# A change to a kernel

A Trainium2 kernel in raw Bass. Each change is traced through the code before it is run; then its result is given, and at the end why.

## The inputs

From the reference program:

~~~python
D_MODEL = 1024
BATCH = 1
SEQ = 512
DEPTH = 2
N_MIXERS = 2
N_HGRN_LAYERS = (DEPTH + 1) // 2
N_ATTN_LAYERS = DEPTH // 2
HGRN_EXPAND = 128
HGRN_HEADS = D_MODEL // HGRN_EXPAND
HGRN_KEY_DIM = HGRN_EXPAND
HGRN_VAL_DIM = D_MODEL // HGRN_HEADS
HGRN_QK_WIDTH = HGRN_HEADS * HGRN_KEY_DIM
HGRN_V_WIDTH = HGRN_HEADS * HGRN_VAL_DIM
HGRN_IN_WIDTH = 2 * HGRN_QK_WIDTH + 2 * HGRN_V_WIDTH
HGRN_CHUNK = 64
ATTN_HEAD_DIM = 128
DILATED_GROUPS = ((128, 1), (512, 4), (2048, 16))
HEADS_PER_GROUP = 4
N_GROUPS = len(DILATED_GROUPS)
ATTN_HEADS = HEADS_PER_GROUP * N_GROUPS
ATTN_WIDTH = ATTN_HEADS * ATTN_HEAD_DIM
ROPE_THETA = 10000.0
D_FF = ((8 * D_MODEL // 3 + 255) // 256) * 256
NORM_EPS = 1e-6
DEPTH_2 = 1
D_RNN = D_MODEL
RG_HEADS = 4
RG_BLOCK = D_RNN // RG_HEADS
RG_C = 8.0
CONV4_WIDTH = 4
D_CONV = D_MODEL
CONV3_WIDTH = 3
D_FF_2 = ((8 * D_MODEL + 3 * 256 - 1) // (3 * 256)) * 256
PLE_DIM = 256
EPS = 1e-6
W_IN = sum(IN_SPLITS)
_drawn_inputs = setup_inputs
def setup_inputs(seed=0):
    out = dict(first_inputs(seed))
    for name, value in second_inputs(seed + 1).items():
        if name != "x":
            out[name + "_2"] = value
    return out
def setup_inputs(seed=0):
    import zlib
    import numpy as np
    out = dict(_drawn_inputs(seed))
    spreads = {}
    factors = {'hgrn_out_norm': 3.08,
     'b_rg_r_2': 61.482,
     'b_rg_i_2': 32.893,
     'g_ple_2': 7.301,
     'norm_ffn': 3.586,
     'attn_w_qkv': 3.229,
     'attn_w_out': 3.226}
    for name, (base, spread) in spreads.items():
        noise = np.random.default_rng([zlib.crc32(name.encode()), seed]).standard_normal(out[name].shape)
        drawn = base * np.exp(spread * noise) if base else spread * noise
        out[name] = __import__('jax').numpy.asarray(drawn.astype(out[name].dtype))
    for name, factor in factors.items():
        out[name] = (out[name] * factor).astype(out[name].dtype)
    return out
~~~

## The kernel

This version passes the check below. Parts that the changes do not touch are left out, as marked.

~~~python
from contextlib import ExitStack
import itertools
import numpy as np
import concourse.bass as bass
from concourse import mybir
F32 = mybir.dt.float32
F32R = mybir.dt.float32r
U8 = mybir.dt.uint8
ALU = mybir.AluOpType
# ... lines 10 to 15 stand in the diff
DFF = 2816
FT = DFF // P
TT = S // P
HG = 8
AH = 12
# ... lines 21 to 25 left out
CUT = 32
# ... lines 27 to 41 left out
def panel_plan():
    at, first = 0, {}
    for name, n in (("f", 4), ("q", 4), ("i", 4), ("g", 4), ("hgrn_out", 4),
# ... lines 45 to 48 left out
                    ("up2", FT), ("down2", 12), ("ple", 1), ("gate", 4)):
# ... lines 50 to 53 left out
def group_plan():
    at, first = 0, {}
    for name, n in (("f", 4), ("q", 4), ("i", 4), ("g", 4), ("hgrn_out", 4),
# ... lines 57 to 60 left out
                    ("up2", FT), ("down2", 4), ("ple", 4), ("gate", 4)):
# ... lines 62 to 64 left out
SQ0 = [KC * m for m in range(5)] + [KC * (m + 1) for m in range(5, 8)]
GAIN = [V_NORM + KC * m for m in range(5)] + [V_NORM + KC * (m + 1) for m in range(5, 8)]
TWIN = 4
OUT_SPLIT = 6
WARM = 10
def splits_before(m):
    return m - 1 + (m > TWIN)
PAN = panel_plan()
GRP = group_plan()
# ... lines 74 to 96 left out
        self.eng, self.sem, self.base, self.k, self.i, self.per = eng, sem, 0, 0, None, 0
# ... lines 98 to 117 left out
def build(nc, wall, x_t, p_t, vecs_d, ident_d, cs_d, lmask_d, amask_d, sel_d, out_t):
    with ExitStack() as ctx:
# ... lines 120 to 122 left out
        def sem(name):
            return ctx.enter_context(nc.semaphore(name))
# ... lines 125 to 128 left out
        sq = sb("sq", [P, 2, S])
        region = {"un": (nc.sbuf_base + 31) // 32 * 32, "sq": (nc.sbuf_base + 31) // 32 * 32 - 2 * UNIT}
        un = sb("un", [P, 2, S])
        ssq = sb("ssq", [P, S])
        region["ssq2"] = (nc.sbuf_base + 31) // 32 * 32
        ssq2 = sb("ssq2", [P, S])
# ... lines 135 to 137 left out
        ones_r = sb("ones_r", [P, P], F32R)
        ones = ones_r[:].bitcast(F32)
# ... lines 140 to 151 left out
        k_endt, state = (t[:, 0:3 * P].rearrange("p (c d) -> p c d", d=P) for t in (ssq, ssq2))
# ... lines 153 to 159 left out
        u_hi = place("u_hi", "u", 0, [P, KC, S], F32R)
        u_lo = place("u_lo", "u", KC, [P, KC, S], F32R)
# ... lines 162 to 171 left out
        gate = place("gate", "a", 36, [P, 4, S])
# ... lines 173 to 189 left out
        av_moved = [place(f"av_moved{n}", *(("un", n - 2) if n // 2 else ("a", 42 + n)), [P, S]) for n in range(TT)]
# ... lines 191 to 203 left out
        m_lo = place("m_lo", "a", 16, [P, KC, S], F32R)
        asq = place("asq", "a", 40, [P, 2, S])
        gel = place("gel", "a", 42, [P, 2, S])
        side = place("side", "a", 0, [P, KC, S])
        sgate = place("sgate", "a", 8, [P, KC, S])
# ... lines 209 to 214 stand in the diff
        MS = PB[4]
        def pair(g):
            return PB[2 * (g % 2)], PB[2 * (g % 2) + 1]
        def token_bank(n_th, t):
# ... lines 219 to 231 left out
        waits_apart = sem("waits_apart")
        act_chain = sem("act_chain")
        dve_chain = sem("dve_chain")
        masks_ready = sem("masks_ready")
# ... lines 236 to 241 stand in the diff
        columns_done = sem("columns_done")
        columns_scaled = sem("columns_scaled")
        rstd_ready = sem("rstd_ready")
        gains_joined = sem("gains_joined")
# ... lines 246 to 255 left out
        u_ready = sem("u_ready")
# ... lines 257 to 340 left out
        sgate_ready = sem("sgate_ready")
        gate_done = sem("gate_done")
        side_done = sem("side_done")
        gained = sem("gained")
        last_part = sem("last_part")
        rstd_out = sem("rstd_out")
        out_ready = sem("out_ready")
        out_ready_pool = sem("out_ready_pool")
        def wait_apart(eng, s, value):
            eng.wait_ge(s, value)
            eng.sem_inc(waits_apart, 1)
        def vec(first, j):
            return vecs[:, first + j:first + j + 1]
        def vec_i(first, i, step, s):
            return vecs[:, bass.ds(i * step + (first + s), 1)]
        def span_of(l):
# ... lines 357 to 434 left out
        def lrow(g):
            return ssq[0:GH, :] if g == 2 else sq[0:GH, g, :]
# ... lines 437 to 447 left out
        def qk_banks(g, t):
            return (PB[6], PB[7]) if (g, t) == (0, 2) else (PB[0], PB[1]) if (g, t) == (0, 3) else pair(GRP[f"a{g}"] + t)
# ... lines 450 to 453 left out
        def part_bank(t, c):
            return PB[5 + c] if t else pair(GRP["gate"] + 3)[c]
# ... lines 456 to 463 left out
        def _(sp):
# ... lines 465 to 509 left out
            sp.dma_start(un[:], p_t.rearrange("(k p) s -> p k s", p=P)).then_inc(p_loaded, 16)
# ... lines 511 to 525 left out
        def _(pool):
# ... lines 527 to 577 left out
            def head_lower(hd):
                pool.wait_ge(osq_upper, hd + 1)
                nc.gpsimd.tensor_tensor(sum_lo[1][:], sq[:, hd % 2, :], sum_hi[1][:].bitcast(F32), ALU.subtract)\
# ... lines 581 to 583 left out
            for n, (a, b) in enumerate(FIRST_PIECES):
                for p in range(2):
                    pool.wait_ge(first_hi, 2 * n + p + 1)
                    c = slice(a * HALF, b * HALF)
                    nc.gpsimd.tensor_tensor(first_wlo[p][:, c], first_raw[p][:, c], first_whi[p][:, c].bitcast(F32),
                                            ALU.subtract).then_inc(first_lo, 1)
# ... lines 590 to 596 left out
            for p in range(PAIRS):
# ... lines 598 to 614 left out
                elif p < PAIRS - 1:
# ... lines 616 to 631 left out
                else:
                    for l in range(1, STEPS):
# ... lines 634 to 638 left out
                        elif l == 6:
# ... lines 640 to 651 left out
        def _(act):
            ch = Chain(act, act_chain)
            def af(out, in_, func, **k):
                return nc.scalar.activation(out, in_, func, **k)
            def conv(p, i=None, step=2):
# ... lines 657 to 664 left out
                af(w_hi[:, s, :], raw[:, s, :], ACT.Copy).then_inc(hi_ready, 1)
            def squares(m, j):
# ... lines 667 to 669 left out
                for a in range(2 if m == TWIN else 1):
                    n = SQ0[m] + (2 * j + a if m == TWIN else j)
                    if n >= 2:
                        act.wait_ge(sum_added, n - 1)
                    k = {"scale": vec(GAIN[m], j)} if a else {}
                    af(sq[:, n % 2, :], h[:, j, :], ACT.Square, **k).then_inc(sq_ready, 1)
            def gain_of(m, j):
                return vec(GAIN[m] + (KC if m == TWIN else 0), j)
            def upper(m, j):
                if m == 0:
                    if j:
                        act.wait_ge(x_loaded[j // 2], 16)
                else:
                    act.wait_ge(h_ready, KC * (m - 1 if m <= TWIN else m) + j + 1)
# ... lines 684 to 693 stand in the diff
                    ch.link(af(rstd2[:], MS[:], ACT.Ln, bias=eps[:, 0:1], scale=1.0 / DM))
                    af(rstd2[:], rstd2[:], ACT.Exp, scale=-0.5).then_inc(r4_ready, 1)
                    act.wait_ge(t5_ready, 1)
                    ch.link(af(rstd[:], sq[:, 0, :], ACT.Ln, bias=eps[:, 0:1], scale=1.0 / DM))
                    af(rstd[:], rstd[:], ACT.Exp, scale=-0.5).then_inc(r5_ready, 1)
# ... lines 699 to 706 left out
            def column_scale():
                act.wait_ge(columns_done, 1)
                bank = PB[5][:, 0:2 * TT * CUT].rearrange("p (k c) -> p k c", c=CUT)
                af(rcol[:], bank[:, :, 0], ACT.Copy).then_inc(columns_scaled, 1)
                act.wait_ge(columns_scaled, 1)
            def residual(p0, per, m, ahead=False):
                for q in range(4):
# ... lines 714 to 717 left out
                    for j in (2 * q, 2 * q + 1):
                        upper(m, j)
                    if not (ahead and q < 2):
                        conv(p0 + per * (q + 1) + 1)
# ... lines 722 to 727 stand in the diff
                    conv(PAN[f"up{f}"] + s + 2)
                    if s == 0:
                        norm_scale(m)
                    act.wait_ge(sgin_ready, FT * f + s + 1)
                    af(sq[:, s, :], sq[:, s, :], ACT.Silu).then_inc(sg_ready, 1)
                with act.Fori(0, FT // 2 - 1) as i:
                    for s in range(2):
                        conv(PAN[f"up{f}"] + s + 4, i)
                        act.wait_ge(sgin_ready, i * 2 + (FT * f + s + 3))
                        af(sq[:, s, :], sq[:, s, :], ACT.Silu).then_inc(sg_ready, 1)
# ... lines 738 to 740 left out
            ch.link(af(eps[:], ones[:, 0:1], ACT.Copy, scale=EPS))
# ... lines 742 to 745 left out
            for n, (a, b) in enumerate(FIRST_PIECES):
                for j in range(a, b):
                    upper(0, j)
                for p in range(2):
                    act.wait_ge(first_loaded[p][n], 16)
                    af(first_whi[p][:, a * HALF:b * HALF], first_raw[p][:, a * HALF:b * HALF], ACT.Copy)\
# ... lines 752 to 771 left out
            def gates(p):
                act.wait_ge(gin_ready, p + 1)
                t = gate[:, 2 * p % 4:2 * p % 4 + 2, :]
# ... lines 775 to 777 left out
            def by_tokens(p0, g, n_th, col, tile):
                conv(p0 + 2)
                for t in range(TT):
# ... lines 781 to 784 left out
                    ins = af(tile(t), token_bank(n_th, t)[:], ACT.Copy, scale=rcol[:, col + t:col + t + 1])
# ... lines 786 to 790 left out
            def keys_by_token(hd):
# ... lines 792 to 794 left out
                af(keys_turned(hd), key_bank(hd)[:, 0:3 * P].rearrange("p (c d) -> p c d", d=P), ACT.Copy)\
                    .then_inc(ket_ready, 1)
            def head_squares(hd):
# ... lines 798 to 800 left out
                af(sq[:, hd % 2, :], tail_bank(hd)[:], ACT.Square).then_inc(osq_ready, 1)
# ... lines 802 to 804 left out
                af(sum_hi[1][:], sq[:, hd % 2, :], ACT.Copy).then_inc(osq_upper, 1)
# ... lines 806 to 813 left out
            def tail(hd, step):
                if step == 0:
                    keys_by_token(hd)
                elif step == 2:
                    head_squares(hd)
            def head_upper(hd):
                act.wait_ge(o_made, hd - (HG - 2) + 1)
                af(o_hi[:, hd, :], root_bank(hd)[:], ACT.Copy).then_inc(ohi_made, 1)
# ... lines 822 to 878 left out
            def halves(g, t):
                for c in range(2):
                    bank = qk_banks(g, t)[c]
                    act.wait_ge(qk_ready, 4 * g + t)
                    af(rot[0:64, c, :], bank[64:128, :], ACT.Copy)
                    af(rot[64:128, c, :], bank[0:64, :], ACT.Copy).then_inc(rot_ready, 1)
            def values(g, c):
# ... lines 886 to 890 left out
                if (g, c) == (0, TT - 1):
                    act.wait_ge(group_free, GRP["a1"] + 1)
# ... lines 893 to 903 left out
                if c == TT - 1:
                    act.wait_ge(group_free, GRP[f"v{g}" if g else "a1"] + (4 if g else 2))
# ... lines 906 to 910 left out
            def weighted_upper(hd):
                act.wait_ge(prod_ready, hd + 1)
                af(ao_hi[:, hd, :], factor_bank(hd)[:], ACT.Copy).then_inc(aohi_ready, 1)
# ... lines 914 to 955 left out
            for g in range(3):
                act.wait_ge(fac_made, g + 1)
                af(fac[0:GH, g, :], erow[:, g, :], ACT.Copy).then_inc(fac_upper, 1)
# ... lines 959 to 978 left out
            norm_scale(TWIN)
            for t in range(4):
# ... lines 981 to 987 left out
                for j in (2 * t, 2 * t + 1):
                    act.wait_ge(x4_made, j + 1)
                    af(x4_hi[:, j, :], x4[:, j, :], ACT.Copy).then_inc(x4_upper, 1)
# ... lines 991 to 993 left out
            act.wait_ge(group_free, GRP["rg"] + 2)
            for s in range(2):
                for q in range(4):
# ... lines 997 to 1000 left out
                    for c in range(2):
# ... lines 1002 to 1004 left out
                        else:
                            if j >= 2:
                                act.wait_ge(xi_ready, j - 1)
                            af(un[:, c, :], rg_banks(q)[c][:], ACT.Sigmoid, bias=vec(V_BI, j)).then_inc(ig_ready, 1)
# ... lines 1009 to 1020 left out
            for j in range(KC):
# ... lines 1022 to 1024 left out
                af(sq[:, s, :], rr[:, j, :], ACT.Tanh, scale=spl[:, 0, j:j + 1]).then_inc(decay_ready, 1)
# ... lines 1026 to 1029 left out
                af(un[:, s, :], un[:, s, :], ACT.Tanh, scale=0.5).then_inc(sgc_ready, 1)
# ... lines 1031 to 1035 left out
            for j in range(KC):
# ... lines 1037 to 1040 left out
                af(sq[:, s, :], sq[:, s, :], ACT.Gelu_apprx_tanh).then_inc(gel_ready, 1)
                af(un[:, s, :], un[:, s, :], ACT.Tanh, scale=0.5).then_inc(gel_ready, 1)
# ... lines 1043 to 1045 left out
                af(m_hi[:, j, :], un[:, s, :], ACT.Copy, scale=0.5).then_inc(mhi_ready, 1)
            residual(PAN["rg_out"], 1, 5)
            ffn(2, 5)
            for q in range(4):
                if q < 3:
                    act.wait_ge(side_done, q + 1)
                else:
                    act.wait_ge(panel_done, PAN["ple"] + 1)
                for c in range(2):
                    ins = af(side[:, 2 * q + c, :], ple_banks(q)[c][:], ACT.Copy)
# ... lines 1056 to 1062 stand in the diff
            nc.scalar.preload_act_table_set("exp_and_others")
            for q in range(3):
                if q < 2:
                    conv(PAN["gate"] + q + 2)
                for c in range(2):
# ... lines 1068 to 1105 left out
        def _(dve):
# ... lines 1107 to 1109 left out
            def lower(m, j):
                dve.wait_ge(uhi_ready, KC * m + j + 1)
                stt(u_lo[:, j, :], h[:, j, :], vec(GAIN[m] + (KC if m == TWIN else 0), j), u_hi[:, j, :].bitcast(F32),
                    ALU.mult, ALU.subtract).then_inc(u_ready, 1)
            def sums(m, j):
                for a in range(2 if m == TWIN else 1):
                    n = SQ0[m] + (2 * j + a if m == TWIN else j)
                    total = ssq2 if a else ssq
                    dve.wait_ge(sq_ready, n + 1)
                    if j == 0:
                        ins = cp(total[:], sq[:, n % 2, :])
                    else:
                        dve.wait_ge(sum_added, n)
                        ins = tt(total[:], total[:], sq[:, n % 2, :], ALU.add)
                    ins.then_inc(sum_added, 1)
            def residual(p0, g0, per, r, m):
                for q in range(4):
                    dve.wait_ge(panel_done, p0 + per * (q + 1))
                    for c in range(2):
                        j = 2 * q + c
                        tt(h[:, j, :], h[:, j, :], pair(g0 + q)[c][:], ALU.add).then_inc(h_ready, 1)
                    dve.wait_ge(h_ready, KC * r + 2 * q + 2)
                    dve.sem_inc(group_free, 1)
                    for c in range(2):
                        lower(m, 2 * q + c)
# ... lines 1135 to 1145 stand in the diff
                dve.wait_ge(ready, before + 2)
                dve.sem_inc(group_free, 1)
            def ffn(f, r, m):
                dve.wait_ge(rstd_ready, m + 1)
                with dve.Fori(0, FT // 2) as i:
                    ch.enter(i, 4)
                    for s in range(2):
                        g = GRP[f"up{f}"] + s
                        dve.wait_ge(panel_done, i * 2 + (PAN[f"up{f}"] + s + 1))
                        tt(sq[:, s, :], pair(g)[0][:], rstd[:], ALU.mult).then_inc(sgin_ready, 1)
                        tt(un[:, s, :], pair(g)[1][:], rstd[:], ALU.mult).then_inc(group_free, 1)
                        dve.wait_ge(group_free, i * 2 + (g + 3))
                        dve.wait_ge(sg_ready, i * 2 + (FT * f + s + 1))
                        ch.link(tt(un[:, s, :], un[:, s, :], sq[:, s, :], ALU.mult))
                        ch.link(cp(act_hi[:, i * 2 + s, :], un[:, s, :]))
                        tt(act_lo[:, i * 2 + s, :], un[:, s, :], act_hi[:, i * 2 + s, :].bitcast(F32),
                           ALU.subtract).then_inc(act_ready, 1)
                ch.leave(FT // 2)
                if f == 2:
                    dve.wait_ge(p_loaded, 16)
                    ch.link(cp(p_hi[:], un[:]))
                    tt(p_lo[:], un[:], p_hi[:].bitcast(F32), ALU.subtract).then_inc(pf_ready, 1)
                residual(PAN[f"down{f}"], GRP[f"down{f}"], 3, r, m + 1)
            dve.wait_ge(vecs_loaded, 16)
            def first_sums(j):
                total = PB[6][:]
                dve.wait_ge(sq_ready, j + 1)
                if j == 1:
                    tt(total, first_sq[:, 0, :], first_sq[:, 1, :], ALU.add).then_inc(sum_added, 2)
                elif j:
                    dve.wait_ge(sum_added, j)
                    tt(total if j < KC - 1 else ssq[:], total, first_sq[:, j, :], ALU.add).then_inc(sum_added, 1)
# ... lines 1178 to 1183 left out
            for k in range(3):
                ins = tt(lb[:, k, :], row[k], lb[:, 3, :], ALU.subtract)
# ... lines 1186 to 1193 left out
            twin = vecs[:, GAIN[TWIN] + KC:GAIN[TWIN] + 2 * KC]
            tt(twin, vecs[:, GAIN[TWIN]:GAIN[TWIN] + KC], twin, ALU.mult).then_inc(gains_joined, 1)
            dve.wait_ge(lb_exp, 1)
            ch.link(tt(lb[:, 3, :], lb[:, 0, :], lb[:, 1, :], ALU.add))
            ch.link(tt(lb[:, 3, :], lb[:, 3, :], lb[:, 2, :], ALU.add))
            ch.link(nc.vector.reciprocal(lb[:, 4, :], lb[:, 3, :]))
            ch.link(tt(lb[:, 0, :], lb[:, 0, :], lb[:, 4, :], ALU.mult))
            ch.link(ts(lb[:, 1, :], lb[:, 0, :], -1.0, 1.0, ALU.mult, ALU.add))
# ... lines 1202 to 1214 left out
            def forgets(p):
                dve.wait_ge(fsig_ready, p + 1)
                for a in range(2):
                    t = forget[:, a * S:(a + 1) * S]
                    ins = ts(t, t, lb[:, 1, 2 * p + a:2 * p + a + 1], lb[:, 0, 2 * p + a:2 * p + a + 1], ALU.mult, ALU.add)
                ins.then_inc(forget_ready, 1)
            def keys(p):
# ... lines 1222 to 1224 left out
                ts(key[p % 2][:], forget[:], -1.0, 1.0, ALU.mult, ALU.add).then_inc(key_ready, 1)
# ... lines 1226 to 1260 left out
            def take_products(p):
                dve.wait_ge(lev_done, 2 * STEPS * p + 2)
                for b in range(P // CUT):
                    at = slice(CUT * b, CUT * (b + 1))
                    bank = PB[5][at, 0:2 * TT * CUT].rearrange("p (n c) -> p n c", c=CUT)
# ... lines 1266 to 1269 left out
            def take_level(p, l):
# ... lines 1271 to 1282 left out
                bank = level_bank(l)[:].rearrange("p (a n c) -> p a n c", a=2 * TT, c=span_of(l))
                nc.vector.copy_predicated(later_half(scores_of_pair[p % 2][:], l), level_mask(l), bank)\
                    .then_inc(lev_free, 2)
            def chunk_states(hd):
                bank, to = tail_bank(hd), states_of(hd)
# ... lines 1288 to 1304 left out
            def head_normed(hd):
# ... lines 1306 to 1310 left out
                tt(o_lo[:, hd, :], out, o_hi[:, hd, :].bitcast(F32), ALU.subtract).then_inc(oh_ready, 1)
            def last_squares_lower(hd):
                dve.wait_ge(osq_upper, hd + 1)
                tt(sum_lo[1][:], sq[:, hd % 2, :], sum_hi[1][:].bitcast(F32), ALU.subtract).then_inc(osq_split, 1)
            def last_made(hd):
# ... lines 1316 to 1318 left out
                tt(out, out, gate[:, hd % 4, :], ALU.mult).then_inc(o_made, 1)
            def last_lower(hd):
                dve.wait_ge(ohi_made, hd - (HG - 2) + 1)
                tt(o_lo[:, hd, :], root_bank(hd)[:], o_hi[:, hd, :].bitcast(F32), ALU.subtract).then_inc(oh_ready, 1)
# ... lines 1323 to 1441 left out
            def rotate(g, t):
                for c in range(2):
                    j = (t // 2) * AH + GH * g + 2 * (t % 2) + c
                    dve.wait_ge(rot_ready, 2 * (4 * g + t) + c + 1)
                    bank = qk_banks(g, t)[c][:]
# ... lines 1447 to 1457 left out
            def maxima(hd):
# ... lines 1459 to 1461 left out
                bank = score_bank(hd)[:].rearrange("p (n c) -> p n c", c=P)
                if hd >= 2 * GH:
                    ch.settle()
                    s_h = blocks_of(hd).rearrange("p (n c) -> p n c", c=CUT)
                    bank = score_bank(hd)[:, 0:TT * CUT].rearrange("p (n c) -> p n c", c=CUT)
# ... lines 1467 to 1565 left out
            def weighted(hd):
                dve.wait_ge(fac_done, hd + 1)
                dve.wait_ge(oraw_ready, hd + 1)
                bank = factor_bank(hd)[:]
                tt(bank, o_raw[:, hd, :], bank, ALU.mult).then_inc(prod_ready, 1)
# ... lines 1571 to 1582 left out
            tt(sq[:, 0, :], sq[:, 0, :], PB[5][:], ALU.mult).then_inc(t5_ready, 1)
# ... lines 1584 to 1609 left out
            def x4_lower(t):
                for j in (2 * t, 2 * t + 1):
                    dve.wait_ge(x4_upper, j + 1)
                    tt(x4_lo[:, j, :], x4[:, j, :], x4_hi[:, j, :].bitcast(F32), ALU.subtract).then_inc(x4_ready, 1)
# ... lines 1614 to 1620 left out
            for j in range(KC):
# ... lines 1622 to 1625 left out
                stt(h[:, j, :], h[:, j, :], vec(GAIN[TWIN], j), rstd2[:], ALU.mult, ALU.mult).then_inc(h_ready, 1)
# ... lines 1627 to 1632 left out
            for j in range(KC):
                dve.wait_ge(ig_ready, j + 1)
                tt(x4[:, j, :], x4[:, j, :], un[:, j % 2, :], ALU.mult).then_inc(xi_ready, 1)
# ... lines 1636 to 1642 left out
            for j in range(KC):
                s, g = j % 2, GRP["bg"] + j
                dve.wait_ge(decay_ready, 3 * j + 3)
                stt(m2[:, j, :], asq[:, s, :], 1.0, sq[:, s, :], ALU.add, ALU.mult).then_inc(m2_ready, 1)
                dve.wait_ge(panel_done, PAN["bg"] + j + 1)
                tt(un[:, s, :], pair(g)[1][:], rstd[:], ALU.mult).then_inc(bin_ready, 1)
# ... lines 1649 to 1655 left out
            for j in range(KC):
                s, g = j % 2, GRP["yg"] + j
                dve.wait_ge(panel_done, PAN["yg"] + j + 1)
                tt(sq[:, s, :], pair(g)[0][:], rstd[:], ALU.mult).then_inc(yin_ready, 1)
                tt(un[:, s, :], pair(g)[1][:], rstd[:], ALU.mult).then_inc(yin_ready, 1)
# ... lines 1661 to 1667 left out
                tt(un[:, s, :], un[:, s, :], cc[:, j, :], ALU.add).then_inc(merged_ready, 1)
# ... lines 1669 to 1674 left out
            def gated(j, n, cut):
# ... lines 1676 to 1678 left out
                stt(h[:, j, cut], x, 0.5, h[:, j, cut], ALU.mult, ALU.add).then_inc(h_ready, 1)
            def last_gain(j, n, cut):
                dve.wait_ge(sq_ready, SQ0[7] + n + 1)
                ts(h[:, j, cut], h[:, j, cut], vec(GAIN[7], j), None, ALU.mult).then_inc(gained, 1)
            dve.wait_ge(rstd_ready, 7)
            for q in range(3):
                g = GRP["gate"] + q
                dve.wait_ge(panel_done, PAN["gate"] + q + 1)
# ... lines 1687 to 1689 left out
                if q == 0:
                    dve.wait_ge(group_free, GRP["gate"] + 2)
# ... lines 1692 to 1694 left out
                for j in (2 * q, 2 * q + 1):
                    dve.wait_ge(sq_ready, SQ0[7] + j + 1)
                    if j == 0:
                        ins = cp(ssq[:], sq8[:, j, :])
                    else:
                        dve.wait_ge(sum_added, SQ0[7] + j)
                        ins = tt(ssq[:], ssq[:], sq8[:, j, :], ALU.add)
                    ins.then_inc(sum_added, 1)
# ... lines 1703 to 1739 left out
        def _(pe):
            def mm(out, lhsT, rhs, start=True, stop=True):
                return nc.tensor.matmul(out, lhsT, rhs, start=start, stop=stop, skip_group_check=True)
            def at(c, i, step):
                return c if i is None else i * step + c
            def panel(p, g, x_hi, x_lo, i=None, pstep=2, gstep=2, ks=tuple(range(KC)), first=True, last=True,
                      inputs=None, m=None, banks=None, norm_at=None, late=False, beside=None, free=None):
                s, nk = p % 2, len(ks)
                banks = banks or pair(g)
                w = [t[:, s, :].rearrange("p (k c) -> p k c", c=HALF) for t in (w_hi, w_lo)]
                pe.wait_ge(hi_ready, at(p + 1, i, pstep))
                if first and free:
                    pe.wait_ge(*free)
                elif first:
                    pe.wait_ge(group_free, at(g + 1, i, gstep))
                if late:
                    ks, last_k, last = ks[:-1], ks[-1], False
                for n, k in enumerate(ks):
                    if m is not None and n == nk // 2 and norm_at is None:
                        norm(m)
                    if beside is not None:
                        beside(n)
                    if inputs is not None:
                        pe.wait_ge(inputs[0], inputs[1] + k + 1)
                    for c in range(2):
                        mm(banks[c][:], w[0][:, n, c * P:(c + 1) * P], x_hi[:, k, :], first and n == 0, False)
                        mm(banks[c][:], w[0][:, n, c * P:(c + 1) * P], x_lo[:, k, :], False, False)
                if norm_at is not None:
                    norm(m)
                if beside is not None:
                    beside(nk)
                pe.wait_ge(lo_ready, at(p + 1, i, pstep))
                for c in range(2):
                    for n, k in enumerate(ks):
                        ins = mm(banks[c][:], w[1][:, n, c * P:(c + 1) * P], x_hi[:, k, :], False,
                                 last and n == nk - 1)
                if late:
                    pe.wait_ge(inputs[0], inputs[1] + last_k + 1)
                    for c in range(2):
                        for a, (v, x) in enumerate(((w[0], x_hi), (w[0], x_lo), (w[1], x_hi))):
                            ins = mm(banks[c][:], v[:, nk - 1, c * P:(c + 1) * P], x[:, last_k, :], False, a == 2)
                ins.then_inc(panel_done, 1)
            def first_panels():
                w = [[t.rearrange("p (k c) -> p k c", c=HALF) for t in (first_whi[p], first_wlo[p])] for p in range(2)]
                def products(a, k, x):
                    for p in range(2):
                        if k in FIRST_CUTS and x is not u_lo:
                            pe.wait_ge((first_hi, first_lo)[a], 2 * FIRST_CUTS.index(k) + p + 1)
                        for c in range(2):
                            ins = mm(pair(p)[c][:], w[p][a][:, k, c * P:(c + 1) * P], x[:, k, :],
                                     k == 0 and a == 0 and x is u_hi, k == KC - 1 and a == 1)
# ... lines 1791 to 1793 left out
                for k in range(KC):
                    pe.wait_ge(uhi_ready, k + 1)
                    products(0, k, u_hi)
                    pe.wait_ge(u_ready, k + 1)
                    products(0, k, u_lo)
                    if k == KC - 1:
                        norm(0)
                    products(1, k, u_hi)
            def project(name, n, x_hi, x_lo, m=None):
                first = 0
                if m is not None:
                    first = 2
                    panel(PAN[name], GRP[name], x_hi, x_lo, inputs=(u_ready, KC * m))
                    panel(PAN[name] + 1, GRP[name] + 1, x_hi, x_lo, m=m)
                if n - first <= 2:
                    for t in range(first, n):
                        panel(PAN[name] + t, GRP[name] + t, x_hi, x_lo)
                else:
                    with pe.Fori(0, (n - first) // 2) as i:
                        for s in range(2):
                            panel(PAN[name] + first + s, GRP[name] + first + s, x_hi, x_lo, i)
            def residual(name, x_hi, x_lo, cuts, inputs, late=False):
                per = len(cuts) - 1
                with pe.Fori(0, 2) as i:
                    for s in range(2):
                        for t in range(per):
                            panel(PAN[name] + per * s + t, GRP[name] + s, x_hi, x_lo, i, 2 * per, 2,
                                  tuple(range(cuts[t], cuts[t + 1])), t == 0, t == per - 1,
                                  inputs if s == 0 else None, late=late and s == 0)
            def by_tokens(p0, g, n_th, tile_of, beside=None):
                for s in range(2):
# ... lines 1825 to 1828 left out
                    for t in range(TT):
                        if s == 0 and t % 2 == 0 and n_th == 2:
                            pe.wait_ge(qk_ready, 2 + t // 2)
                        elif s == 0 and t % 2 == 0 and (n_th or t):
                            pe.wait_ge(group_free, g + t // 2 + 1)
                        for n in range(4):
                            k = 4 * s + n
                            for a, (x, v) in enumerate(((u_hi, w[0]), (u_lo, w[0]), (u_hi, w[1]))):
                                ins = mm(token_bank(n_th, t)[:], tile_of(x[:, k, :], t), v[:, n, :], k == 0 and a == 0,
# ... lines 1838 to 1840 left out
                        elif s:
                            ins.then_inc(tok_done, 1)
                        if beside:
                            beside(s, t)
            def norm(m):
# ... lines 1846 to 1853 stand in the diff
                if m == 0:
                    for t in range(TT):
                        ins = mm(PB[5][:, t:t + 1], near(ssq, t), ones[:, 0:1])
                ins.then_inc(ms_ready, 1)
            def token_columns():
# ... lines 1859 to 1864 left out
            def last_sum(t):
                pe.wait_ge(sum_added, SQ0[7] + 6)
                mm(sum_bank(t)[:, tokens(t)], ones[:], ssq[:, tokens(t)], True, False)
                for c in range(2):
                    pe.wait_ge(sq_ready, SQ0[7] + 6 + 2 * t + c + 1)
                    ins = mm(sum_bank(t)[:, tokens(t)], ones[:], sq8[:, 6 + c, tokens(t)], False, c == 1)
                ins.then_inc(ms_ready, 1)
            def last_gates(p, g):
                w = [t[:, p % 2, :].rearrange("p (k c) -> p k c", c=HALF) for t in (w_hi, w_lo)]
                def part(t, c, k, v, x, first, last):
                    return mm(part_bank(t, c)[:, tokens(t)], v[:, k, c * P:(c + 1) * P], x[:, k, tokens(t)], first, last)
                pe.wait_ge(hi_ready, p + 1)
                pe.wait_ge(group_free, g + 1)
                for c in range(2):
                    for k in range(KC):
                        part(0, c, k, w[0], u_hi, k == 0, False)
                        part(0, c, k, w[0], u_lo, False, False)
                pe.wait_ge(lo_ready, p + 1)
                for c in range(2):
                    for k in range(KC):
                        ins = part(0, c, k, w[1], u_hi, False, k == KC - 1)
                    ins.then_inc(last_part, 1)
                for c in range(2):
                    for k in range(KC):
                        part(1, c, k, w[0], u_hi, k == 0, False)
                        part(1, c, k, w[0], u_lo, False, False)
                        ins = part(1, c, k, w[1], u_hi, False, k == KC - 1)
# ... lines 1892 to 1898 left out
            def ffn(f, m):
                project(f"up{f}", FT, u_hi, u_lo, m)
# ... lines 1901 to 1903 left out
            for n in range(WARM):
                ins = mm(near(PB[5], n % TT), ones[:], ones[:])
# ... lines 1906 to 1908 left out
            def k_step(n, k, x_hi, x_lo):
# ... lines 1910 to 1914 left out
                for c in range(2):
                    for a, (v, x) in enumerate(((w[0], x_hi), (w[0], x_lo), (w[1], x_hi))):
                        ins = mm(pair(n)[c][:], v[:, k, c * P:(c + 1) * P], x[:, k, :], k == 0 and a == 0,
# ... lines 1918 to 1924 left out
            def early_late(bank, k, q, m, b, col):
                early, late = slice(2 * m * b, 2 * m * b + m), slice(2 * m * b + m, 2 * m * (b + 1))
                return mm(bank[early, col + m * b:col + m * (b + 1)], k[:, early], q[:, late])
            def early_late_beside(l, k, q, c):
                m = span_of(l)
                for b in range(P // (2 * m)):
                    early, late = slice(2 * m * b, 2 * m * b + m), slice(2 * m * b + m, 2 * m * (b + 1))
                    ins = mm(level_bank(l)[beside_rows(m, b, c % 2), c // 2 * m:(c // 2 + 1) * m], k[:, early], q[:, late])
                return ins
            def level(p, l, a):
# ... lines 1935 to 1943 left out
                elif a == 0 and not later:
# ... lines 1945 to 1949 left out
                if a == 0:
                    if l == 0 and p:
                        pe.wait_ge(lev_free, 2 * STEPS * p)
                    elif l > 1:
# ... lines 1954 to 1987 left out
            def outputs(hd):
# ... lines 1989 to 1991 left out
                bank = tail_bank(hd)
# ... lines 1993 to 1998 left out
            def mean_squares(hd):
# ... lines 2000 to 2003 left out
                mm(root_bank(hd)[:], ones_r[:], sum_lo[1][:], False, True).then_inc(oms_done, 1)
# ... lines 2005 to 2080 left out
            def weigh(hd):
                g, c = hd // GH, (hd % GH) * P
                bank = weigh_bank(hd)
# ... lines 2084 to 2102 left out
            def factor(hd):
# ... lines 2104 to 2108 left out
                mm(factor_bank(hd)[:], sel_r[:, hd % GH, :], fac[:, hd // GH, :]).then_inc(fac_done, 1)
# ... lines 2110 to 2125 left out
            for t in range(4):
                panel(PAN["a2"] + t, GRP["a2"] + t, u_hi, u_lo, beside=beside_a2 if t == 1 else None)
                turn(t + 3)
                score(t + 4)
            def beside_v1(s, t):
# ... lines 2131 to 2134 left out
                elif (s, t) == (1, 2):
                    score(10)
                    score(11)
                elif (s, t) == (1, 3):
# ... lines 2139 to 2141 left out
            def beside_v2(s, t):
# ... lines 2143 to 2146 left out
                elif (s, t) == (0, 3):
                    pe.wait_ge(lrow_ready, 3)
                elif (s, t) == (1, 0):
                    for hd in (4, 5, 6, 7):
                        weigh(hd)
                elif (s, t) == (1, 1):
# ... lines 2153 to 2155 left out
                elif (s, t) == (1, 2):
                    factor(2)
                    factor(3)
                elif (s, t) == (1, 3):
                    factor(4)
                    factor(5)
            by_tokens(PAN["v1"], GRP["v1"], 3, far, beside_v1)
            by_tokens(PAN["v2"], GRP["v2"], 4, far, beside_v2)
            p, g, cuts = PAN["attn_out"], GRP["attn_out"], (range(0, 6), range(6, AH))
            def beside_first(n):
                if n == 3:
                    factor(6)
                    factor(7)
                    pe.wait_ge(group_free, GRP["attn_out"] + 2)
                    weigh(8)
                    weigh(9)
                elif n in (4, 5):
# ... lines 2173 to 2177 left out
            panel(p, g, ao_hi, ao_lo, ks=cuts[0], last=False, inputs=(ao_ready, 0), beside=beside_first)
            factor(8)
            factor(9)
            panel(p + 1, g, ao_hi, ao_lo, ks=cuts[1], first=False, inputs=(ao_ready, 0), beside=beside_second)
            for q in range(1, 4):
                for t in range(2):
                    panel(p + 2 * q + t, g + q, ao_hi, ao_lo, ks=cuts[t], first=t == 0, last=t == 1)
            ffn(1, 3)
            for t in range(4):
                if t == 3:
                    pe.wait_ge(t5_ready, 1)
                panel(PAN["rx"] + t, GRP["rx"] + min(t, 1), u_hi, u_lo, banks=rx_banks(t), m=TWIN if t == 1 else None,
                      inputs=None if t else (u_ready, KC * TWIN))
            project("cx", KC, u_hi, u_lo)
            for s in range(2):
# ... lines 2193 to 2195 left out
                for q in range(4):
                    g = GRP["rg"] + 4 * s + q
                    pe.wait_ge(group_free, g - 1)
                    pe.wait_ge(x4_ready, 2 * q + 2)
                    for c in range(2):
                        for n in range(2):
                            k = 2 * q + n
                            for a, (v, x) in enumerate(((w[0], x4_hi), (w[0], x4_lo), (w[1], x4_hi))):
                                ins = mm(rg_banks(q)[c][:], v[:, k, c * P:(c + 1) * P], x[:, k, :],
                                         n == 0 and a == 0, n == 1 and a == 2)
                    ins.then_inc(gate_done if q < 3 else panel_done, 1)
            project("bg", KC, u_hi, u_lo)
            project("yg", KC, u_hi, u_lo)
# ... lines 2209 to 2214 left out
            for q in range(4):
                if q != 2:
                    pe.wait_ge(group_free, GRP["ple"] + q + 1)
                for c in range(2):
                    j = 2 * q + c
                    for k in range(2):
                        for a, (v, x) in enumerate(((w[0], p_hi), (w[0], p_lo), (w[1], p_hi))):
# ... lines 2222 to 2229 stand in the diff
            last_gates(PAN["gate"] + 3, GRP["gate"] + 3)
            for _ in range(9):
                mm(part_bank(0, 0)[:, 0:P], ones[:], ones[:])
            last_sum(1)
def _tiles(v):
# ... lines 2235 to 2291 left out
    return np.eye(P, dtype=np.float32), cs.astype(np.float32), lmask, amask.astype(np.float32), sel
def kernel(**inputs):
    import concourse.bacc as _bacc
    from concourse.bass_utils import run_bass_kernel_spmd as _run
    i = {k: np.asarray(v) for k, v in inputs.items()}
# ... lines 2297 to 2309 left out
~~~

## The check

Each version is built for the chip and then run in the instruction-level simulator with its race detector on. The run must end, and the outputs must be finite and agree with the reference within bounds. A version can fail by a data race, a semaphore race, a deadlock, NaN or inf, wrong values, a read of memory that it has not written, or a refusal by the build. The simulator fills memory that was never written with NaN and refuses most reads of bytes that still belong to an earlier tile.

## Change 1, to the kernel above

~~~diff
--- before.py
+++ after.py
@@ -10,6 +10,7 @@
 ACT = mybir.ActivationFunctionType
 AX_X = mybir.AxisListType.X
 P = 128
+HP = P // 2
 S = 512
 DM = 1024
 KC = DM // P
@@ -209,6 +210,7 @@
         sq8 = place("sq8", "a", 16, [P, KC, S])
         sum_hi = [place(f"sum_hi{a}", where, 0, [P, S], F32R) for a, where in enumerate(("sq", "un"))]
         sum_lo = [place(f"sum_lo{a}", where, 1, [P, S], F32R) for a, where in enumerate(("sq", "un"))]
+        sum_turn = [t[:, 1, :] for t in (sq, un)]
         p_hi = place("p_hi", "ssq2", 0, [P, 2, S], F32R)
         p_lo = place("p_lo", "un", 0, [P, 2, S], F32R)
         PB = [ctx.enter_context(nc.psum_tensor(f"bank{i}", [P, S], F32)) for i in range(8)]
@@ -236,6 +238,8 @@
         h_ready = sem("h_ready")
         sq_ready = sem("sq_ready")
         sum_added = sem("sum_added")
+        sum_turned = sem("sum_turned")
+        sum_folded = sem("sum_folded")
         sum_upper = sem("sum_upper")
         sum_split = sem("sum_split")
         ms_ready = sem("ms_ready")
@@ -684,10 +688,14 @@
                 if m == TWIN and j == 0:
                     act.wait_ge(gains_joined, 1)
                 af(u_hi[:, j, :], h[:, j, :], ACT.Copy, scale=gain_of(m, j)).then_inc(uhi_ready, 1)
+            def turned_sums(m):
+                for a in range(2 if m == TWIN else 1):
+                    act.wait_ge(sum_added, SQ0[m] + (2 * KC - 1 + a if m == TWIN else KC))
+                    af(sum_turn[a][0:HP, :], (ssq2 if a else ssq)[HP:P, :], ACT.Copy).then_inc(sum_turned, 1)
             def upper_sums(m):
                 for a in range(2 if m == TWIN else 1):
-                    act.wait_ge(sum_added, SQ0[m] + (2 * KC - 1 + a if m == TWIN else KC))
-                    af(sum_hi[a][:], (ssq2 if a else ssq)[:], ACT.Copy).then_inc(sum_upper, 1)
+                    act.wait_ge(sum_folded, splits_before(m) + a + 1)
+                    af(sum_hi[a][0:HP, :], (ssq2 if a else ssq)[0:HP, :], ACT.Copy).then_inc(sum_upper, 1)
             def norm_scale(m):
                 act.wait_ge(ms_ready, m + 1)
                 if m == TWIN:
@@ -722,6 +730,7 @@
                     for j in (2 * q, 2 * q + 1):
                         squares(m, j)
                 if m < 6:
+                    turned_sums(m)
                     upper_sums(m)
             def ffn(f, m):
                 for s in range(2):
@@ -1056,7 +1065,9 @@
                     if q == 0 and c == 0:
                         act.wait_ge(group_free, GRP["ple"] + 2)
                 ins.then_inc(group_free, 1)
-                if q == 1:
+                if q == 0:
+                    turned_sums(6)
+                elif q == 1:
                     upper_sums(6)
             conv(PAN["gate"] + 1)
             norm_scale(6)
@@ -1135,11 +1146,13 @@
                     for c in range(2):
                         sums(m, 2 * q + c)
                 for a in range(2 if m == TWIN else 1):
+                    total = (ssq2 if a else ssq)[0:HP, :]
+                    dve.wait_ge(sum_turned, splits_before(m) + a + 1)
+                    tt(total, total, sum_turn[a][0:HP, :], ALU.add).then_inc(sum_folded, 1)
+                for a in range(2 if m == TWIN else 1):
                     dve.wait_ge(sum_upper, splits_before(m) + a + 1)
-                    if m == TWIN:
-                        dve.wait_ge(sum_added, SQ0[m] + 2 * KC)
-                    tt(sum_lo[a][:], (ssq2 if a else ssq)[:], sum_hi[a][:].bitcast(F32), ALU.subtract)\
-                        .then_inc(sum_split, 1)
+                    tt(sum_hi[a][HP:P, :], (ssq2 if a else ssq)[0:HP, :], sum_hi[a][0:HP, :].bitcast(F32),
+                       ALU.subtract).then_inc(sum_split, 1)
             def scaled_pair(g, tiles, ready, before):
                 for c in range(2):
                     tt(tiles[c], pair(g)[c][:], rstd[:], ALU.mult).then_inc(ready, 1)
@@ -1846,8 +1859,7 @@
                 if 0 < m < 7:
                     for a, bank in enumerate((MS, PB[5]) if m == TWIN else (MS,)):
                         pe.wait_ge(sum_split, splits_before(m) + a + 1)
-                        mm(bank[:], ones_r[:], sum_hi[a][:], True, False)
-                        ins = mm(bank[:], ones_r[:], sum_lo[a][:], False, True)
+                        ins = mm(bank[:], ones_r[:], sum_hi[a][:])
                 else:
                     pe.wait_ge(sum_added, SQ0[m] + KC)
                     ins = mm(MS[:], ones[:], ssq[:])
@@ -2222,8 +2234,7 @@
                             ins = mm(ple_banks(q)[c][:], v[:, k, j * P:(j + 1) * P], x[:, k, :],
                                      k == 0 and a == 0, k == 1 and a == 2)
                 ins.then_inc(side_done if q < 3 else panel_done, 1)
-            norm(6)
-            panel(PAN["gate"], GRP["gate"], u_hi, u_lo, inputs=(u_ready, KC * 6))
+            panel(PAN["gate"], GRP["gate"], u_hi, u_lo, inputs=(u_ready, KC * 6), m=6)
             for q in range(1, 4):
                 if q < 3:
                     panel(PAN["gate"] + q, GRP["gate"] + q, u_hi, u_lo)
~~~

### Trace

1. The diff, in order.
- `HP = 64`.
- `sum_turn = [t[:, 1, :] for t in (sq, un)]`: slot 1 of `sq` and of `un`, the same bytes as `sum_lo[0]` and `sum_lo[1]`.
- New semaphores `sum_turned` and `sum_folded`.
- ACT `turned_sums(m)`: copies rows 64..127 of the total to rows 0..63 of `sum_turn[a]`. `upper_sums` now waits on `sum_folded` and writes only rows 0..63 of `sum_hi[a]`.
- ACT `residual`: calls `turned_sums(m)` before `upper_sums(m)`. For m=6 the call sits in the ple loop, at q=0, and the upper half follows at q=1.
- DVE `residual`: folds `total[0:64] += sum_turn`, then writes the remainder to rows 64..127 of `sum_hi[a]`. The twin's wait `dve.wait_ge(sum_added, SQ0[m] + 2 * KC)` goes away.
- PE `norm`: one matmul over `sum_hi[a]` instead of two.
- PE tail: `norm(6)` moves inside the first gate panel through `m=6`.

2. Arithmetic of the fold. The total has 128 rows, and the ones matmul sums over rows. After the fold, rows 0..63 hold row r plus row r+64. Rows 0..63 of `sum_hi` hold the rounded part and rows 64..127 hold the remainder, so one 128-row contraction gives hi plus lo. The value is right if every input is intact.

3. Operand legality. The ACT copy reads rows 64..127 and writes rows 0..63; the kernel's `halves` already moves rows across that way, from PSUM. The fold on DVE has both SBUF inputs starting at partition 0. The remainder op has both inputs at partition 0 and its output at 64; the Trainium skill warns about two SBUF inputs that start in different quadrants, and here the inputs share one. The matmul operands are full 128-row F32R tiles.

4. Counts of the new semaphores. `splits_before(m) = m - 1 + (m > 4)`. For m=1 the wait is 1; m=2 gives 2; m=3 gives 3; m=4 gives 4 and 5; m=5 gives 6; m=6 gives 7. One increment per total gives the same numbers, so `sum_turned` and `sum_folded` match their waits.

5. Is slot 1 of `sq` free when ACT writes it, for m=1? `SQ0[1] = 8`, and the squares are n = 8..15, slot `n % 2`. ACT waits for `sum_added >= 16`. The last square, n=15, sits in slot 1, and its reader increments the count to 16. So both slots have been read. ACT then reads `ssq[64:128]` complete, and DVE's later fold writes only `ssq[0:64]` after `sum_turned`. m=2 and m=3 repeat this at 24 and 32. `sum_hi[0]` is slot 0, whose last reader, n=14, is also below 16.

6. The twin, m=4. It is reached after `ffn(1, 3)`, through `residual` with m=4, which is below 6, so `turned_sums(4)` runs. `SQ0[4] = 32`, and `n = SQ0[m] + (2 * j + a if m == TWIN else j)`. At j=7: a=0 gives n=46, slot 0, added to `ssq`; a=1 gives n=47, slot 1, added to `ssq2`.

7. DVE, at n=47: `dve.wait_ge(sq_ready, 48)`, `dve.wait_ge(sum_added, 47)`, then `tt(ssq2, ssq2, sq[:, 1, :])` with an increment to 48. It starts reading slot 1 only once the count stands at 47.

8. ACT, `turned_sums(4)`, a=0: `act.wait_ge(sum_added, SQ0[m] + (2 * KC - 1 + a ...))` = 32 + 15 + 0 = 47. It then copies `ssq[64:128]` into `sum_turn[0][0:HP, :]`, which is `sq[0:64, 1, :]`. The source is complete, since n=46 brought the count to 47. The destination still holds square n=47.

9. Does anything else hold that write until the count is 48? ACT's own squares wait for `sum_added >= n - 1`, at most 46. The wait for 48 belongs to a=1 and comes after the a=0 copy in program order. `sum_turned` and `sum_folded` order DVE after ACT, not ACT after DVE's n=47 add. The `residual` lines shown between the squares and `turned_sums` hold no further wait. So at count 47 both engines are released at once: DVE reads `sq[:, 1, :]` while ACT writes rows 0..63 of it.

10. Was this covered before? The old a=0 copy at 47 went to `sum_hi[0]`, slot 0, whose last square n=46 had been read. Slot 1 was written only by DVE, after the removed wait for `SQ0[m] + 2 * KC` = 48. The new writer of slot 1 keeps the weaker bound of 47, so the protection is lost.

11. `un` for the twin, a=1: ACT writes `un[0:64, 1, :]` at count 48. The previous use of `un` is DVE's ffn(1) work, which feeds `act_ready`, the down projection, and `h_ready`, which ACT awaited in `upper(4, j)`. The printed parts of that chain fit; PE's wait on `act_ready` is not printed. `ssq2` is complete at 48.

12. m=5 and m=6: `SQ0[5] = 48` with the wait at 56, and `SQ0[6] = 56` with the wait at 64. Both are single totals, with slots as in step 5. `p_lo` lies in `un` and `p_hi` starts at `ssq2`; m=6 touches neither of them.

13. The moved `norm(6)` runs at n=4 of the gate panel. It writes `MS = PB[4]`, while the panel uses one of the pairs in banks 0..3. It waits for `sum_split >= 7`, which comes from DVE after ACT's q=1 step; ACT's `norm_scale(6)` comes after that, so the printed lines show no cycle here.

14. Weighing. The fault in steps 6 to 10 holds on every run: the write of `sq[0:64, 1, :]` and DVE's read of square n=47 have no ordering edge, whichever lands first. The damage, if ACT wins, is a wrong `ssq2`, but the race detector should object to the pair itself before any output is compared. Earlier norms m=1..3 are clean, so the twin's first total is the first place to fail. The forecast is a data race on `sq` slot 1.

Verdict before the run: it fails with a data race (chance of passing: 4 in 100).

### Result

The version failed with a data race.

~~~text
RaceCondition: Single-core race (core 0)
WRITE(sq) without proper synchronization with prior op WRITE(sq) which is Activation instruction #495, but this WRITE is only synchronized with Activation instructions through #494.
Prior Instruction I-1579 : ACT Activation wait:S[sum_added]>=46 out=[dt.float32@sq_set+512:[[1024, 128], [1, 512]]] in=[dt.float32@h_set+3584:[[4096, 128], [1, 512]], 0, dt.float32@vecs_set+39:[[185, 128], [1, 1]], 0] func=ActivationFunctionType.Square  update:S[sq_ready]++1
Current Instruction I-1581 : ACT Activation wait:S[sum_added]>=47 out=[dt.float32@sq_set+512:[[1024, 64], [1, 512]]] in=[dt.float32@ssq_set+32768:[[512, 64], [1, 512]], 0, 1, 0] func=ActivationFunctionType.Copy  update:S[sum_turned]++1
~~~

## Trying a fix

Steps 6 to 10 found this fault. I-1579 is square n=47 into slot 1, waiting for 46; I-1581 is the a=0 copy over its rows 0..63, released at 47. The repair must hold that copy until `sum_added` reaches 48, when slot 1 has been read.

~~~diff
--- before.py
+++ after.py
@@ -691,5 +691,5 @@
             def turned_sums(m):
                 for a in range(2 if m == TWIN else 1):
-                    act.wait_ge(sum_added, SQ0[m] + (2 * KC - 1 + a if m == TWIN else KC))
+                    act.wait_ge(sum_added, SQ0[m] + (2 * KC if m == TWIN else KC))
                     af(sum_turn[a][0:HP, :], (ssq2 if a else ssq)[HP:P, :], ACT.Copy).then_inc(sum_turned, 1)
             def upper_sums(m):
~~~

At 48 DVE has read both slots of `sq`, so the copy follows square n=47 and its reader. The increment to 48 depends only on squares already issued, so the wait adds no cycle. The single totals keep their counts, and the fold and remainder remain ordered by `sum_turned`, `sum_folded` and `sum_upper`. The remaining risk is a later fault hidden so far, at m=5, m=6 or the moved `norm(6)`; the printed lines show none. Chance of passing: 88 in 100.

The patched version passed the check.

The run confirms that waiting for 48 cures the race, and the moved `norm(6)` raised nothing further; the patched version was not run on a chip. The overlap of the a=0 copy with DVE's add of n=47 is given up. "Must" is too strong: a destination already free at 47 would also serve. "Depends only on squares already issued" is wrong: `dve.wait_ge(sum_added, n)` adds DVE's preceding adds, without a cycle.

## Why change 1 failed

Count 47 means that DVE has added n=46; it proves nothing about square n=47. By the race detector's message, even two ACT writes to the same bytes need synchronization: a wait or an explicit drain. Before the change, the remainder reached slot 1 through DVE, behind its wait for `SQ0[m] + 2 * KC`.

The result can be wrong on a chip as well: nothing in the failing code orders the copy against DVE's read, so `ssq2` may take in overwritten rows 0..63 (not run).

The trace in hindsight. The forecast was right. Steps 8 to 10 decided it: the bound of 47 guards slot 0, while the copy writes slot 1.

The message reports that copy against the earlier ACT write of square n=47, not against the DVE read that the trace named; neither pair is ordered, and the wait for 48 orders both.

Step 9 is false in "at count 47 both engines are released at once": DVE's add also needs `sq_ready` of 48, so square n=47 must have finished, while ACT needs only 47. Step 9 is also false on `sum_folded`: DVE posts it and ACT's `upper_sums` waits for it, so it orders ACT after DVE, but that wait comes after the a=0 copy, which stays unordered.

The result settles that m=1 to m=3 raise nothing earlier. Step 11 rested partly on an unprinted PE wait; the patched version's pass bears out its reading of `un` slot 1 at count 48, and steps 12 and 13 for m=5, m=6 and the moved norm.

To carry over. When a write goes to other bytes than before, recheck that its waits order it after the last write and the last read of those bytes, including an earlier write by the same engine.
